# A change to a kernel

A Trainium2 kernel in raw Bass. Each change is traced through the code before it is run; then its result is given, and at the end why.

## The inputs

From the reference program:

~~~python
D_MODEL = 1024
BATCH = 1
SEQ = 128
DEPTH = 2
DEC_BATCH = 1
DEC_SEQ = 1024
PAST_LEN = 128
GRID_W = 64
HEAD_DIM = 64
ROPE_PAIRS = HEAD_DIM // 4
ROPE_THETA = 10000.0
Q_BLOCK = 128
EPS = 1e-6
DA_HEADS = 4
DA_VDIM = 2 * HEAD_DIM
DA_QK_W = DA_HEADS * 2 * HEAD_DIM
DA_W = DA_HEADS * DA_VDIM
ML_HEADS = 4
ML_DIM = 128
ML_W = ML_HEADS * ML_DIM
ML_CHUNK = 128
N_GATES = 2 * 2 * ML_HEADS
EVEN_WIDTHS = (DA_QK_W, DA_QK_W, DA_W, ML_W, ML_W, ML_W, ML_W, N_GATES)
EVEN_IN = 2 * DA_QK_W + DA_W + 4 * ML_W + N_GATES
MIX_W = DA_W + ML_W
GQA_Q_HEADS = 16
GQA_KV_HEADS = 4
GQA_GROUP = GQA_Q_HEADS // GQA_KV_HEADS
ODD_WIDTHS = (GQA_Q_HEADS * HEAD_DIM, GQA_KV_HEADS * HEAD_DIM, GQA_KV_HEADS * HEAD_DIM)
ODD_IN = (GQA_Q_HEADS + 2 * GQA_KV_HEADS) * HEAD_DIM
D_FF = -(-8 * D_MODEL // (3 * 256)) * 256
N_EVEN = (DEPTH + 1) // 2
N_ODD = DEPTH // 2
F32 = jnp.float32
kernel_name = 'hybrid_flow_diffattn_mlstm_gqa_step'
~~~

The reference program's inputs, by name, type and shape:

~~~text
x_prompt: float32 [1, 128, 1024]
x_sample: float32 [1, 1024, 1024]
c: float32 [1, 1024]
cache_da_k: float32 [1, 1, 128, 4, 2, 64]
cache_da_v: float32 [1, 1, 128, 4, 128]
state_mlstm_C: float32 [1, 1, 2, 4, 128, 128]
state_mlstm_n: float32 [1, 1, 2, 4, 128]
state_mlstm_m: float32 [1, 1, 2, 4]
cache_gqa_k: float32 [1, 1, 128, 4, 64]
cache_gqa_v: float32 [1, 1, 128, 4, 64]
c_ctx: float32 [1024]
norm1: float32 [2, 1024]
norm2: float32 [2, 1024]
w_mod: float32 [2, 1024, 6144]
b_mod: float32 [2, 6144]
w_in_even: float32 [1, 1024, 3600]
b_gate_even: float32 [1, 2, 2, 4]
qk_gain_even: float32 [1, 2, 2, 64]
lam_even: float32 [1, 4, 64]
da_norm_even: float32 [1, 128]
ml_norm_even: float32 [1, 128]
w_out_even: float32 [1, 1024, 1024]
w_in_odd: float32 [1, 1024, 1536]
qk_gain_odd: float32 [1, 2, 64]
w_out_odd: float32 [1, 1024, 1024]
w_ffn_in: float32 [2, 1024, 5632]
w_ffn_out: float32 [2, 2816, 1024]
~~~

## The kernel

This version passes the check below. Parts that the changes do not touch are left out, as marked.

~~~python
from contextlib import ExitStack
import numpy as np
import concourse.bass as bass
from concourse import mybir
F32 = mybir.dt.float32
F32R = mybir.dt.float32r
ACT = mybir.ActivationFunctionType
ALU = mybir.AluOpType
AX = mybir.AxisListType
P = 128
D = 1024
KB = D // P
NT = 9
NL = NT - 1
# ... lines 15 to 30 left out
_SIZES = [("ident", P), ("mask_fwd", P), ("mask_bwd", P), ("cos", NL * 32), ("sin", NL * 32),
# ... lines 32 to 47 left out
class Program:
# ... lines 49 to 91 left out
    def load_parameters(self):
# ... lines 93 to 95 left out
        with ExitStack() as s:
            prod = self.sb(s, "lam_products", [P, 2, HD])
            dots = self.sb(s, "lam_dots", [P, 2])
            exps = self.sb(s, "lam_exps", [P, 2])
            with nc.Block() as block:
# ... lines 101 to 104 left out
                def _(act):
# ... lines 106 to 108 left out
                    nc.scalar.activation(exps[:], dots[:], ACT.Exp).then_inc(silu, 1)
                @block.vector
                def _(dve):
# ... lines 112 to 117 left out
                    link(nc.vector.tensor_tensor(self.map_weight[:, 1:2], exps[:, 1:2], exps[:, 0:1], ALU.subtract))
# ... lines 119 to 124 left out
    def modulation(self):
# ... lines 126 to 129 left out
        w_hi_done, w_lo_done, product, row_read, turned, own, split, acc_read = (
            self.sem("mod_" + x) for x in ("w_hi", "w_lo", "product", "row_read", "turned", "vector", "cond_split", "acc_read"))
        with ExitStack() as s:
# ... lines 133 to 147 left out
            with nc.Block() as block:
                @block.sync
                def _(sync):
                    def body(layer, c, parity, again):
                        for h in range(2):
                            n = (layer * MOD_CHUNKS + c) * 2 + h
                            slot = 2 * parity + h
                            if again:
                                sync.wait_ge(w_lo_done, n - 3)
                            sync.dma_start(raw[:, slot], w_mod[layer, c, h]).then_inc(loaded[slot], 16)
                    over_chunks(sync, body)
                @block.scalar
                def _(act):
                    def body(layer, c, parity, again):
                        chunk = layer * MOD_CHUNKS + c
                        for h in range(2):
                            slot = 2 * parity + h
                            act.wait_ge(loaded[slot], (c - parity) * 8 + (layer * (MOD_CHUNKS // 2) + 1) * 16)
                            if again:
                                act.wait_ge(product, chunk - 1)
                            nc.scalar.activation(hi[:, slot], raw[:, slot], ACT.Copy).then_inc(w_hi_done, 1)
                    over_chunks(act, body)
                @block.vector
                def _(dve):
# ... lines 172 to 175 left out
                    def body(layer, c, parity, again):
                        chunk = layer * MOD_CHUNKS + c
                        for h in range(2):
                            slot = 2 * parity + h
                            dve.wait_ge(w_hi_done, chunk * 2 + h + 1)
                            nc.vector.tensor_tensor(lo[:, slot], raw[:, slot], hi[:, slot].bitcast(F32), ALU.subtract).then_inc(w_lo_done, 1)
                        dve.wait_ge(product, chunk + 1)
# ... lines 183 to 204 left out
                def _(pe):
                    pe.wait_ge(split, 2)
                    def turn(chunk, c, parity):
                        pe.wait_ge(row_read, chunk + 1)
                        for b in range(4):
                            out = acc[:, bass.ds(c * 4 + b, 1), :].rearrange("p a c -> p (a c)")
                            mm = nc.tensor.matmul(out, row[:, parity, b * P:(b + 1) * P], self.ident[0:4, 0:4], start=True, stop=True)
                        mm.then_inc(turned, 1)
                    def body(layer, c, parity, again):
# ... lines 214 to 216 left out
                        for k in range(KB):
                            if k % 4 == 0:
                                pe.wait_ge(w_lo_done, chunk * 2 + k // 4 + 1)
                            slot, cols = 2 * parity + k // 4, slice((k % 4) * 512, (k % 4 + 1) * 512)
                            for part in ((hi, lo) if k == 0 else (lo, hi)):
                                if part is hi:
                                    mm = nc.tensor.matmul(rbank[:, parity], cond[:, k], hi[:, slot, cols], start=(k == 0), stop=(k == KB - 1))
                                else:
                                    nc.tensor.matmul(rbank[0:2, parity], cond[:, k, 0:2], lo[:, slot, cols], start=False, stop=False,
                                                     skip_group_check=True)
                        mm.then_inc(product, 1)
                        turn(chunk, c, parity)
# ... lines 229 to 236 left out
    def norm(self, layer, which):
# ... lines 238 to 249 left out
        NB, NH = 4, 3
# ... lines 251 to 327 left out
    def project(self, weights, chunks, out=None, gates=False, residual=None, normed=()):
# ... lines 329 to 333 left out
        OB = NT if out is not None else 2
# ... lines 335 to 340 left out
        def over_chunks(eng, body):
            body(0, 0, False)
            if chunks > 1:
                body(1, 1, False)
            if chunks // 2 > 1:
                with eng.Fori(1, chunks // 2) as i:
                    body(i * 2, 0, True)
                    body(i * 2 + 1, 1, True)
            if chunks > 2 and chunks % 2:
                body(chunks - 1, 0, True)
        with ExitStack() as s:
# ... lines 352 to 368 left out
            with nc.Block() as block:
                @block.sync
                def _(sync):
# ... lines 372 to 380 left out
                    def body(c, parity, again):
                        last = isinstance(c, int) and c == chunks - 1
                        if not last:
# ... lines 384 to 386 left out
                        if out is not None:
                            for t in range(NT):
                                if not (isinstance(c, int) and c < len(normed)):
                                    sync.wait_ge(tile_read, c * NT + t + 1)
                                elif t == 0:
                                    sync.wait_ge(gained, c * NT + 1)
                                else:
                                    sync.wait_ge(roped, c * NL + t)
                                sync.dma_start(out[c, t], ob[:, t]).then_inc(stored[t], 16)
                    over_chunks(sync, body)
                    if out is not None:
                        for i in range(OB):
                            sync.wait_ge(stored[i], 16 * chunks)
                @block.scalar
                def _(act):
# ... lines 402 to 410 left out
                    def body(c, parity, again):
                        fixed = isinstance(c, int)
                        if not (fixed and c == chunks - 1):
# ... lines 414 to 425 left out
                def _(pool):
# ... lines 427 to 437 left out
                    def body(c, parity, again):
                        fixed = isinstance(c, int)
                        if not (fixed and c == chunks - 1):
# ... lines 441 to 453 left out
                def _(pe):
# ... lines 455 to 464 left out
                    def body(c, parity, again):
# ... lines 466 to 468 left out
                        for t in range(NT):
                            if t >= 3:
                                pe.wait_ge(tile_read, c * NT + t - 2)
                            elif not (isinstance(c, int) and c == 0):
# ... lines 473 to 485 left out
                def _(dve):
# ... lines 487 to 508 left out
                    def rotary(c, t):
# ... lines 510 to 517 left out
                        if c + t > 1:
                            dve.wait_ge(roped, c * NL + t - 1)
# ... lines 520 to 525 left out
                    def body(c, parity, again):
# ... lines 527 to 538 left out
                        for t in range(NT):
# ... lines 540 to 542 left out
                            else:
                                cols = slice(c * 512, (c + 1) * 512)
                                slot = (c * NT + t) % OB
                                if not fresh or t >= OB:
                                    dve.wait_ge(gated, c * NT + t - OB + 1)
                                nc.vector.tensor_tensor(ob[:, slot], bank[:, t % 3],
                                                        residual["gate"][:, 0 if t == 0 else 1, cols], ALU.mult).then_inc(tile_read, 1)
                                dve.wait_ge(tile_read, c * NT + t + 1)
                                nc.vector.tensor_tensor(self.x[:, t, cols], self.x[:, t, cols], ob[:, slot],
                                                        ALU.add).then_inc(gated, 1)
                    over_chunks(dve, body)
                    if gates:
                        dve.wait_ge(tile_done, chunks * NT + 1)
# ... lines 556 to 558 left out
    def feed_forward(self, layer, gate_rows):
# ... lines 560 to 573 left out
        with ExitStack() as s:
# ... lines 575 to 585 left out
            with nc.Block() as block:
                @block.sync
                def _(sync):
# ... lines 589 to 592 left out
                    def body(g, first, last):
                        for j, (u, nxt) in enumerate(TURN[:2] if last else TURN):
# ... lines 595 to 598 left out
                def _(act):
                    def make(n_loads, slot, u):
                        act.wait_ge(loaded[slot], 16 * n_loads)
                        nc.scalar.activation(hi[:, u], raw[:, slot], ACT.Copy).then_inc(hi_done, 1)
                    for u in range(4):
                        make(u // RAW + 1, u % RAW, u)
                    def body(g, first, last):
                        def turn(j):
                            u, nxt = TURN[j]
                            if nxt:
                                act.wait_ge(up_sum if u % 2 else gate_sum, g * 2 + u // 2 + 1)
                            elif not first:
                                act.wait_ge(y_sum, g * 18)
                            make(g * (UNITS // RAW) + (4 + j) // RAW + 1, (4 + j) % RAW, u)
                        turn(0)
                        turn(1)
                        for b in range(2):
# ... lines 616 to 621 left out
                            if not last:
                                turn(2 + 2 * b)
                                turn(3 + 2 * b)
                    over_groups(act, body)
                @block.gpsimd
                def _(pool):
                    def make(n, slot, u):
                        pool.wait_ge(hi_done, n)
                        pool.tensor_tensor(lo[:, u], raw[:, slot], hi[:, u].bitcast(F32), ALU.subtract).then_inc(lo_done, 1)
                    def add(g, m):
                        t, half = m // 2, m % 2
                        pool.wait_ge(y_read, g * 18 + m + 1)
                        cols = slice(half * 512, (half + 1) * 512)
# ... lines 635 to 637 left out
                    def body(g, first, last):
                        for j, (u, nxt) in enumerate(TURN[:2] if last else TURN):
# ... lines 640 to 646 left out
                def _(pe):
# ... lines 648 to 664 left out
                    def body(g, first, last):
# ... lines 666 to 671 left out
                        if not last:
# ... lines 673 to 675 left out
                        for m in range(18):
                            t, half = m // 2, m % 2
                            cols = slice(half * 512, (half + 1) * 512)
# ... lines 679 to 681 left out
                            for b in range(2):
                                nc.tensor.matmul(ybank[:, half], hid_hi[:, b, mine], hi[:, 4 + b, cols], start=(b == 0), stop=False)
                                nc.tensor.matmul(ybank[:, half], hid_hi[:, b, mine], lo[:, 4 + b, cols], start=False, stop=False)
                                mm = nc.tensor.matmul(ybank[:, half], hid_lo[:, b, mine], hi[:, 4 + b, cols], start=False, stop=(b == 1))
# ... lines 686 to 689 left out
                def _(dve):
                    def body(g, first, last):
# ... lines 692 to 703 left out
                        for m in range(18):
                            t, half = m // 2, m % 2
# ... lines 706 to 708 left out
                            nc.vector.tensor_tensor(y[:, m % YB], ybank[:, half], gate_rows[:, 0 if t == 0 else 1, half * 512:half * 512 + 512],
# ... lines 710 to 799 left out
    def differential_queries(self, src, keys, values):
        nc = self.nc
        M = 4
# ... lines 803 to 805 left out
        s_done, reduced, m_done, e_done = (self.sem("da_" + x) for x in ("scores", "chunk_min", "minus_max", "exps"))
        summed, scaled, weighted, mixed = (self.sem("da_" + x) for x in ("sums", "scaled", "weighted", "mixed"))
        pt_turned, pt_hi, pt_lo, pv_done = (self.sem("da_" + x) for x in ("p_turned", "p_hi", "p_lo", "pv"))
        o_low_part, o_read, squared, o_reduced, averaged, o_steps, normed, on_turned, on_hi, on_lo = (self.sem("da_" + x) for x in
            ("o_low_part", "o_read", "o_squared", "o_reduced", "o_averaged", "o_steps", "o_normed", "o_turned", "o_hi", "o_lo"))
        class Unit:
            def __init__(self, t, h, ctx):
                self.t, self.h, self.ctx = t, h, ctx
                self.groups, self.blocks = (1, 1) if ctx else (3, 3)
                self.chunks, self.width = (1, P) if ctx else (3, CW)
# ... lines 816 to 818 left out
                self.tr = self.n if ctx else (t - 1) * (3 * M) + (M + 3 * h)
                self.ring = h if ctx else M + 3 * h
                self.slot = h % 2
        def step_units(t, h, kind):
# ... lines 823 to 831 left out
            else:
                nxt = None if kind == "last" else Unit(t + 1, 0, False)
            return x, back(x), back(back(x)), nxt
        def over_steps(eng, step):
# ... lines 836 to 839 left out
            with eng.Fori(2, NL) as t:
                for h in range(M):
                    step(*step_units(t, h, "latent"))
            for h in range(M):
                step(*step_units(NL, h, "last"))
            step(None, Unit(NL, M - 1, False), Unit(NL, M - 2, False), None)
            step(None, None, Unit(NL, M - 1, False), None)
        with ExitStack() as s2:
# ... lines 848 to 862 left out
            sbank = self.ps(s2, "score_banks", [P, 4, 512])
# ... lines 864 to 866 left out
            def probs(x, m):
                return first_map[:, x.slot] if m == 0 else second_map[:]
            def ends_tile(w):
                return w is not None and w.h == M - 1
            def turns_tile(w):
                return w is not None and w.h == 0 and not w.ctx
            with nc.Block() as block:
# ... lines 874 to 887 left out
                def _(pool):
                    def row_sum(x, m):
                        sum_, parts = total[:, x.slot, m:m + 1], sums[:, x.slot, m]
                        pool.wait_ge(e_done, x.s + x.chunks * (m + 1))
# ... lines 892 to 914 left out
                    def step(x, v, w, nxt):
                        if x is not None:
                            mine = probs(x, 0)[:, 0:x.chunks * x.width]
                            scale = row_sum(x, 0)
                            pool.tensor_tensor(mine, mine, scale.broadcast_to([P, x.chunks * x.width]), ALU.mult).then_inc(scaled, 1)
                            scale = row_sum(x, 1)
                            pool.tensor_tensor(scale, scale, self.map_weight[:, 1:2], ALU.mult).then_inc(weighted, 1)
                        if ends_tile(w):
# ... lines 923 to 925 left out
                def _(pe):
# ... lines 927 to 935 left out
                    def scores(x, n):
                        if n == 0:
                            pe.wait_ge(q_lo, x.n + 1)
                        if not (x.ctx and x.h < 2):
                            pe.wait_ge(e_done, x.s + (n - 3))
                        m, c = n // x.chunks, n % x.chunks
                        these = keys[:, 2 * x.h + m, 0:1, :] if x.ctx else keys[:, 2 * x.h + m, 1 + 3 * c:4 + 3 * c, :]
                        these = these.rearrange("p b k -> p (b k)")
                        out = sbank[:, (x.bank + n) % 4, 0:x.width]
                        nc.tensor.matmul(out, qT_hi[:, x.slot, m], these, start=True, stop=False)
                        nc.tensor.matmul(out, qT_lo[:, x.slot, m], these, start=False, stop=True).then_inc(s_done, 1)
                    def turn(v, i):
                        if v is None or i >= v.groups:
                            return
                        if i == 0:
                            pe.wait_ge(mixed, v.n + 1)
                        if not (v.ctx and v.h < 2):
                            pe.wait_ge(pt_lo, v.tr + (i - 1))
                        for b in range(v.blocks):
                            k = i * v.blocks + b
                            mm = nc.tensor.transpose(tbank[:, (v.ring + i) % 2, b * P:(b + 1) * P],
                                                     first_map[:, v.slot, k * P:(k + 1) * P], self.ident)
                        mm.then_inc(pt_turned, 1)
                    def product(w, i):
                        if w is None or i >= w.groups:
                            return
                        pe.wait_ge(pt_lo, w.tr + (i + 1))
                        if i == 0 and not (w.ctx and w.h == 0):
                            pe.wait_ge(o_read, w.n)
                        for b in range(w.blocks):
                            block, ring, cols = 0 if w.ctx else 1 + 3 * i + b, (w.ring + i) % 3, slice(b * P, (b + 1) * P)
                            end = i == w.groups - 1 and b == w.blocks - 1
                            out = obank[:, 0:2 * P]
                            nc.tensor.matmul(out, pT_hi[:, ring, cols], values[:, block, w.h], start=(i == 0 and b == 0), stop=False)
                            mm = nc.tensor.matmul(out, pT_lo[:, ring, cols], values[:, block, w.h], start=False, stop=end)
                        mm.then_inc(pv_done, 1)
# ... lines 972 to 974 left out
                            mm = nc.tensor.transpose(qbank[:, i], on[:, i], self.ident)
                        mm.then_inc(on_turned, 1)
                    def score_chunks(x, first, end, nxt):
                        if x is None:
                            return
                        for n in range(first, end):
                            if n < 2 * x.chunks:
                                scores(x, n)
# ... lines 983 to 998 stand in the diff
                            if nxt is not None:
                                pe.wait_ge(q_lo, nxt.n + 1)
                            turn_tile(w.t - 1)
                    turn_queries(Unit(0, 0, True), None)
                    scores(Unit(0, 0, True), 0)
                    over_steps(pe, step)
                    turn_tile(NL)
                @block.scalar
                def _(act):
                    def queries_hi(x):
                        act.wait_ge(q_turned, x.n + 1)
                        nc.scalar.activation(qT_hi[:, x.slot], qbank[:, 0:2], ACT.Copy).then_inc(q_hi, 1)
                    def exps(x, m, v):
                        act.wait_ge(m_done, x.n * 2 + (m + 1))
                        if m == 0 and v is not None and not (v.ctx and v.h == 0):
                            act.wait_ge(pt_turned, v.tr)
                        if m == 1 and v is not None:
                            act.wait_ge(mixed, v.n + 1)
                        for c in range(x.chunks):
                            w = x.width
                            nc.scalar.activation(probs(x, m)[:, c * w:(c + 1) * w], sbank[:, (x.bank + m * x.chunks + c) % 4, 0:w], ACT.Exp,
                                                 bias=nb[:, m:m + 1], scale=-1.0,
                                                 accum_out=sums[:, x.slot, m, c:c + 1]).then_inc(e_done, 1)
                    def probs_hi(v, i):
                        if v is None or i >= v.groups:
                            return
                        act.wait_ge(pt_turned, v.tr + (i + 1))
                        if not (v.ctx and v.h < 3):
                            act.wait_ge(pv_done, v.tr + (i - 2))
                        w = v.blocks * P
                        nc.scalar.activation(pT_hi[:, (v.ring + i) % 3, 0:w], tbank[:, (v.ring + i) % 2, 0:w], ACT.Copy).then_inc(pt_hi, 1)
                    def output_low_part(w):
                        act.wait_ge(pv_done, w.tr + w.groups)
                        if not (w.ctx and w.h == 0):
                            act.wait_ge(o_read, w.n)
                        nc.scalar.activation(low_part[:], obank[:, P:2 * P], ACT.Copy).then_inc(o_low_part, 1)
                    def tile_hi(t):
                        act.wait_ge(on_turned, t + 1)
                        cols = slice(t * P, (t + 1) * P) if isinstance(t, int) else bass.ds(t * P, P)
                        nc.scalar.activation(self.hi[:, 0:M, cols], qbank[:], ACT.Copy).then_inc(on_hi, 1)
                    def step(x, v, w, nxt):
                        if x is not None:
                            exps(x, 0, v)
# ... lines 1042 to 1051 stand in the diff
                            tile_hi(w.t - 1)
                    queries_hi(Unit(0, 0, True))
                    over_steps(act, step)
                    tile_hi(NL)
                @block.vector
                def _(dve):
                    def queries_lo(x):
                        dve.wait_ge(q_hi, x.n + 1)
                        nc.vector.tensor_tensor(qT_lo[:, x.slot], qbank[:, 0:2], qT_hi[:, x.slot].bitcast(F32), ALU.subtract).then_inc(q_lo, 1)
                    def maximum(x, m, v):
                        ch = x.chunks
                        for c in range(ch):
                            n = m * ch + c
                            dve.wait_ge(s_done, x.s + (n + 1))
                            nc.vector.tensor_reduce(low[:, m, c:c + 1], sbank[:, (x.bank + n) % 4, 0:x.width], AX.X, ALU.min).then_inc(reduced, 1)
                        dve.wait_ge(reduced, x.s + (m + 1) * ch)
                        if v is not None:
                            dve.wait_ge(e_done, x.s - v.chunks * (1 - m))
                        nc.vector.tensor_reduce(nb[:, m:m + 1], low[:, m, 0:ch], AX.X, ALU.min).then_inc(m_done, 1)
                    def mix(v):
                        dve.wait_ge(scaled, v.n + 1)
                        dve.wait_ge(weighted, v.n + 1)
                        cols = slice(0, v.chunks * v.width)
                        nc.vector.scalar_tensor_tensor(out=first_map[:, v.slot, cols], in0=second_map[:, cols], scalar=total[:, v.slot, 1:2],
                                                       in1=first_map[:, v.slot, cols], op0=ALU.mult, op1=ALU.add).then_inc(mixed, 1)
                    def probs_lo(v, i):
                        if v is None or i >= v.groups:
                            return
                        dve.wait_ge(pt_hi, v.tr + (i + 1))
                        ring, w = (v.ring + i) % 3, v.blocks * P
                        nc.vector.tensor_tensor(pT_lo[:, ring, 0:w], tbank[:, (v.ring + i) % 2, 0:w], pT_hi[:, ring, 0:w].bitcast(F32),
                                                ALU.subtract).then_inc(pt_lo, 1)
                    def take_output(w):
                        dve.wait_ge(o_low_part, w.n + 1)
                        if w.h == 0 and not w.ctx:
                            dve.wait_ge(on_turned, w.t)
                        nc.vector.tensor_tensor(on[:, w.h], obank[:, 0:P], low_part[:], ALU.add).then_inc(o_read, 1)
                    def mean_squares(t):
                        dve.wait_ge(squared, t + 1)
                        nc.vector.tensor_reduce(st[:, 0], on2[:], AX.X, ALU.add).then_inc(o_reduced, 1)
                        dve.wait_ge(o_reduced, t + 1)
                        nc.vector.tensor_scalar(st[:, 1], st[:, 0], 1.0 / P, EPS, ALU.mult, ALU.add).then_inc(averaged, 1)
                    def tile_lo(t):
                        dve.wait_ge(on_hi, t + 1)
                        cols = slice(t * P, (t + 1) * P) if isinstance(t, int) else bass.ds(t * P, P)
                        nc.vector.tensor_tensor(self.lo[:, 0:M, cols], qbank[:], self.hi[:, 0:M, cols].bitcast(F32), ALU.subtract).then_inc(on_lo, 1)
# ... lines 1098 to 1103 stand in the diff
                            mix(v)
                        probs_lo(w, 2)
                        if nxt is not None:
                            queries_lo(nxt)
                        if x is not None:
                            maximum(x, 1, v)
                        if turns_tile(w):
# ... lines 1111 to 1120 stand in the diff
        M = 4
        NB = NT
        CW = 3 * P
        q_loaded = [self.sem(f"q_loaded{g}") for g in range(M)]
        q_turned, q_hi, q_lo = (self.sem("gq_" + x) for x in ("turned", "hi", "lo"))
        s_done, reduced, m_done, e_done = (self.sem("gq_" + x) for x in ("scores", "chunk_min", "minus_max", "exps"))
        summed, scaled = (self.sem("gq_" + x) for x in ("sums", "scaled"))
        pt_turned, pt_hi, pt_lo, pv_done = (self.sem("gq_" + x) for x in ("p_turned", "p_hi", "p_lo", "pv"))
        o_low_part, o_read, o_hi, o_lo = (self.sem("gq_" + x) for x in ("o_low_part", "o_read", "o_hi", "o_lo"))
        class Unit:
            def __init__(self, t, g, ctx):
                self.t, self.g, self.ctx = t, g, ctx
                self.blocks = 1 if ctx else NB
                self.chunks, self.width = (1, P) if ctx else (3, CW)
# ... lines 1135 to 1137 left out
                self.tr = self.n if ctx else (t - 1) * (M * NB) + (M + NB * g)
                self.ring = g if ctx else M + NB * g
                self.sums = self.n * M if ctx else (t - 1) * (3 * M * M) + (M * M + 3 * M * g)
                self.slot = g % 2
        def step_units(t, g, kind):
# ... lines 1143 to 1151 left out
            else:
                nxt = None if kind == "last" else Unit(t + 1, 0, False)
            return x, back(x), back(back(x)), nxt
        def over_steps(eng, step):
# ... lines 1156 to 1159 left out
            with eng.Fori(2, NL) as t:
                for g in range(M):
                    step(*step_units(t, g, "latent"))
            for g in range(M):
                step(*step_units(NL, g, "last"))
            step(None, Unit(NL, M - 1, False), Unit(NL, M - 2, False), None)
            step(None, None, Unit(NL, M - 1, False), None)
        with ExitStack() as s2:
# ... lines 1168 to 1170 left out
            probs = self.sb(s2, "probs", [P, 2, M, NB * P])
# ... lines 1172 to 1179 left out
            sbank = self.ps(s2, "score_banks", [P, 4, 512])
# ... lines 1181 to 1184 left out
            with nc.Block() as block:
# ... lines 1186 to 1199 left out
                def _(pool):
                    def scale(x, m):
                        mine, sum_ = probs[:, x.slot, m, 0:x.blocks * P], total[:, x.slot, m:m + 1]
                        parts = sums[:, x.slot, m]
                        pool.wait_ge(e_done, x.s + x.chunks * (m + 1))
# ... lines 1205 to 1214 left out
                        pool.tensor_tensor(mine, mine, sum_.broadcast_to([P, x.blocks * P]), ALU.mult).then_inc(scaled, 1)
# ... lines 1216 to 1230 left out
                def _(pe):
# ... lines 1232 to 1240 left out
                    def scores(x, n):
                        if n == 0:
                            pe.wait_ge(q_lo, x.n + 1)
                        if not (x.ctx and x.g == 0):
                            pe.wait_ge(e_done, x.s + (n - 3))
                        m, c = n // x.chunks, n % x.chunks
                        these = keys[:, x.g, 0:1, :] if x.ctx else keys[:, x.g, 1 + 3 * c:4 + 3 * c, :]
                        these = these.rearrange("p b k -> p (b k)")
                        out = sbank[:, n % 4, 0:x.width]
                        nc.tensor.matmul(out, qT_hi[:, x.slot, m], these, start=True, stop=False)
                        nc.tensor.matmul(out, qT_lo[:, x.slot, m], these, start=False, stop=True).then_inc(s_done, 1)
                    def bank_free(v, i):
# ... lines 1253 to 1259 stand in the diff
                            if nxt is not None:
                                pe.wait_ge(q_lo, nxt.n + 1)
                        bank_free(v, i)
                        for m in range(M):
                            mm = nc.tensor.transpose(tbank[:, (v.ring + i) % 3, m * P:(m + 1) * P],
# ... lines 1265 to 1271 stand in the diff
                            pe.wait_ge(o_read, v.n)
                        block, ring = 0 if v.ctx else 1 + i, (v.ring + i) % 4
# ... lines 1274 to 1325 stand in the diff
                @block.scalar
                def _(act):
# ... lines 1328 to 1340 stand in the diff
                        if v is None or i >= v.blocks:
                            return
                        act.wait_ge(pt_turned, v.tr + (i + 1))
                        if not v.ctx:
                            act.wait_ge(pv_done, v.tr + (i - 3))
                        nc.scalar.activation(pT_hi[:, (v.ring + i) % 4], tbank[:, (v.ring + i) % 3], ACT.Copy).then_inc(pt_hi, 1)
                    def output_low_part(w):
                        act.wait_ge(pv_done, w.tr + w.blocks)
                        if not (w.ctx and w.g == 0):
# ... lines 1350 to 1376 stand in the diff
                def _(dve):
                    def queries_lo(x, v):
                        dve.wait_ge(q_hi, x.n + 1)
                        hi, lo = (b[:, x.slot].rearrange("p m q -> p (m q)") for b in (qT_hi, qT_lo))
                        nc.vector.tensor_tensor(lo, queries_bank(v), hi.bitcast(F32), ALU.subtract).then_inc(q_lo, 1)
                    def maximum(x, m, v):
                        i, ch = m % 2, x.chunks
                        for c in range(ch):
                            n = m * ch + c
                            dve.wait_ge(s_done, x.s + (n + 1))
                            nc.vector.tensor_reduce(low[:, i, c:c + 1], sbank[:, n % 4, 0:x.width], AX.X, ALU.min).then_inc(reduced, 1)
# ... lines 1388 to 1390 left out
                        elif m == 0 and v is not None:
                            dve.wait_ge(e_done, x.s - v.chunks)
                        nc.vector.tensor_reduce(nb[:, i:i + 1], low[:, i, 0:ch], AX.X, ALU.min).then_inc(m_done, 1)
                    def probs_lo(v, i):
                        if v is None or i >= v.blocks:
                            return
                        dve.wait_ge(pt_hi, v.tr + (i + 1))
                        ring = (v.ring + i) % 4
                        nc.vector.tensor_tensor(pT_lo[:, ring], tbank[:, (v.ring + i) % 3], pT_hi[:, ring].bitcast(F32), ALU.subtract).then_inc(pt_lo, 1)
                    def take_output(w):
                        dve.wait_ge(o_low_part, w.n + 1)
                        if not (w.ctx and w.g == 0):
                            dve.wait_ge(o_lo, w.n)
                        nc.vector.tensor_tensor(oT[0:HD], obank[0:HD, 0:M:2], low_part[:, 0:M:2], ALU.add)
                        nc.vector.tensor_tensor(oT[HD:P], obank[0:HD, 1:M:2], low_part[:, 1:M:2], ALU.add).then_inc(o_read, 1)
                    def step(x, v, w, nxt):
# ... lines 1407 to 1410 left out
                        probs_lo(w, 6)
                        if x is not None:
                            maximum(x, 1, v)
                        if nxt is not None:
                            queries_lo(nxt, v)
                        probs_lo(w, 7)
                        probs_lo(w, 8)
                        if x is not None:
# ... lines 1419 to 1430 stand in the diff
        nc = self.nc
        R = 36
        padded, turned, own, act_own, cols_turned, cols_read, stored, row_zero = (
            self.sem("mg_" + x) for x in ("padded", "turned", "vector", "scalar", "cols_turned", "cols_read", "stored", "row_zero"))
        NQ = 6
        with ExitStack() as s:
            gp = self.sb(s, "gates_padded", [P, NT, 2, R])
            gi = self.sb(s, "gate_i", [R, TOK])
# ... lines 1439 to 1448 left out
            with nc.Block() as block:
                @block.vector
                def _(dve):
# ... lines 1452 to 1454 left out
                    for d in range(2):
                        for k in range(2):
                            last = nc.vector.tensor_copy(gp[:, :, k, 32 * d:32 * d + 4], g[:, :, d, k])
                            if d and k:
                                last.then_inc(padded, 1)
# ... lines 1460 to 1486 left out
                    for p, step in sets:
                        last = P - 1 if step > 0 else 0
# ... lines 1489 to 1495 left out
                        link(nc.vector.tensor_tensor(tiles(ws), tiles(a), over(tiles(r)[:, :, last:last + 1]), ALU.subtract))
                        link(nc.vector.tensor_tensor(tiles(dec), over(mp[p, :, None]), over(tiles(r)[:, :, last:last + 1]), ALU.subtract))
# ... lines 1498 to 1504 left out
                def _(act):
                    act.wait_ge(own, self.n_abs)
                    nc.scalar.activation(ef[:], ef[:], ACT.Exp).then_inc(act_own, 1)
# ... lines 1508 to 1510 left out
                    for p in (slice(0, 4), slice(32, 36)):
                        nc.scalar.activation(row[p, 2:NQ], row[p, 2:NQ], ACT.Exp).then_inc(act_own, 1)
# ... lines 1513 to 1535 left out
    def mlstm(self, src):
# ... lines 1537 to 1549 left out
        with ExitStack() as s2:
# ... lines 1551 to 1555 left out
            with nc.Block() as block:
# ... lines 1557 to 1573 left out
                def _(pe):
                    def scores(t):
                        pe.wait_ge(q_read, t + 1)
                        pe.wait_ge(k_read, t + 1)
                        if t >= 2:
                            pe.wait_ge(s_read, t - 1)
                        for h in range(H):
                            cols = slice(h * P, (h + 1) * P)
                            mm = nc.tensor.matmul(sb_[:, t % 2, cols], kT[:, t % 2, cols], qT[:, t, cols], start=True, stop=True)
                        mm.then_inc(scored, 1)
                    for t in range(NT):
# ... lines 1585 to 1593 left out
                        if t > 0:
                            scores(t - 1)
                    scores(NT - 1)
# ... lines 1597 to 1617 left out
        with ExitStack() as s2:
# ... lines 1619 to 1639 left out
            with nc.Block() as block:
# ... lines 1641 to 1712 left out
                def _(act):
                    def body(n, d, tile, first):
                        act.wait_ge(arg_done, n + 1)
                        for h in range(H):
                            cols = slice(h * P, (h + 1) * P)
                            nc.scalar.activation(wt[:, d, cols], arg[:, d, cols], ACT.Exp, bias=col[:, d, A, h:h + 1]).then_inc(w_done, 1)
# ... lines 1719 to 1885 left out
def layout(i):
# ... lines 1887 to 1892 left out
    tok = np.arange(NL * P)
    freqs = np.float32(10000.0) ** (-np.arange(16, dtype=np.float32) / np.float32(16))
    ang = np.stack([(tok // 64).astype(np.float32)[:, None] * freqs, (tok % 64).astype(np.float32)[:, None] * freqs], axis=1)
    for name, v in (("cos", np.cos(ang)), ("sin", np.sin(ang))):
        cols[name] = v.reshape(NL, P, 32).transpose(1, 0, 2).reshape(P, -1)
# ... lines 1898 to 1950 left out
~~~

## The check

Each version is built for the chip and then run in the instruction-level simulator with its race detector on. The run must end, and the outputs must be finite and agree with the reference within bounds. A version can fail by a data race, a semaphore race, a deadlock, NaN or inf, wrong values, a read of memory that it has not written, or a refusal by the build. The simulator fills memory that was never written with NaN and refuses most reads of bytes that still belong to an earlier tile.

## Change 1, to the kernel above

~~~diff
--- before.py
+++ after.py
@@ -983,16 +983,17 @@
                             elif nxt is not None:
                                 scores(nxt, 0)
                     def step(x, v, w, nxt):
-                        if x is not None:
-                            score_chunks(x, 1, x.chunks + 1, nxt)
+                        half = x.chunks if x is not None else 0
+                        score_chunks(x, 1, half + 1, nxt)
                         turn(w, 2)
                         if nxt is not None:
                             turn_queries(nxt, w.t if w is not None and w.h == 1 and not w.ctx else None)
                         product(w, 0)
+                        score_chunks(x, half + 1, half + 2, nxt)
                         product(w, 1)
+                        score_chunks(x, half + 2, half + 3, nxt) if half > 1 else None
                         product(w, 2)
-                        if x is not None:
-                            score_chunks(x, x.chunks + 1, 2 * x.chunks + 1, nxt)
+                        score_chunks(x, half + 3, 2 * half + 1, nxt) if half > 1 else None
                         turn(v, 0)
                         turn(v, 1)
                         if turns_tile(w):
@@ -1042,10 +1043,10 @@
                         probs_hi(w, 2)
                         if nxt is not None:
                             queries_hi(nxt)
+                        if x is not None:
+                            exps(x, 1, v)
                         if w is not None:
                             output_low_part(w)
-                        if x is not None:
-                            exps(x, 1, v)
                         probs_hi(v, 0)
                         probs_hi(v, 1)
                         if turns_tile(w):
@@ -1098,6 +1099,8 @@
                     def step(x, v, w, nxt):
                         if x is not None:
                             maximum(x, 0, v)
+                        if turns_tile(w):
+                            mean_squares(w.t - 1)
                         probs_lo(w, 0)
                         probs_lo(w, 1)
                         if v is not None:
@@ -1111,10 +1114,9 @@
                             tile_lo(w.t - 1)
                         if w is not None:
                             take_output(w)
-                        if ends_tile(w):
-                            mean_squares(w.t)
                     queries_lo(Unit(0, 0, True))
                     over_steps(dve, step)
+                    mean_squares(NL)
                     tile_lo(NL)
     def grouped_queries(self, src, keys, values):
         nc = self.nc
@@ -1253,7 +1255,7 @@
                         if v is not None and not (v.ctx and v.g < 3):
                             pe.wait_ge(pt_lo, v.tr + (i - 2))
                     def turn(v, i, nxt):
-                        if i >= v.blocks:
+                        if v is None or i >= v.blocks:
                             return
                         if i == 0:
                             pe.wait_ge(scaled, v.heads + M)
@@ -1265,7 +1267,7 @@
                                                      probs[:, v.slot, m, i * P:(i + 1) * P], self.ident)
                         mm.then_inc(pt_turned, 1)
                     def product(v, i):
-                        if i >= v.blocks:
+                        if v is None or i >= v.blocks:
                             return
                         pe.wait_ge(pt_lo, v.tr + (i + 1))
                         if i == 0 and not (v.ctx and v.g == 0):
@@ -1274,52 +1276,47 @@
                         out = obank[:].rearrange("p m q -> p (m q)")
                         nc.tensor.matmul(out, values[:, block, v.g], pT_hi[:, ring], start=(i == 0), stop=False)
                         nc.tensor.matmul(out, values[:, block, v.g], pT_lo[:, ring], start=False, stop=(i == v.blocks - 1)).then_inc(pv_done, 1)
-                    def score_chunks(x, m, nxt, last=False):
-                        if x is None:
+                    def next_scores(x, m, i, nxt):
+                        if x is None or (x.ctx and i < 2):
                             return
-                        n = x.chunks * (m + 1)
-                        for k in ([n] if last else range(x.chunks * m + 1, n)):
-                            if k < M * x.chunks:
-                                scores(x, k)
-                            elif nxt is not None:
-                                scores(nxt, 0)
+                        n = m + 1 if x.ctx else 3 * m + 1 + i
+                        if n < M * x.chunks:
+                            scores(x, n)
+                        elif nxt is not None:
+                            scores(nxt, 0)
                     def step(x, v, w, nxt):
-                        score_chunks(x, 0, nxt)
-                        score_chunks(x, 0, nxt, last=True)
-                        if w is not None:
-                            product(w, 3)
-                            turn(w, 7, None)
-                            product(w, 4)
-                            turn(w, 8, None)
-                        score_chunks(x, 1, nxt)
+                        turn(w, 4, None)
+                        next_scores(x, 0, 0, nxt)
+                        turn(w, 5, None)
+                        next_scores(x, 0, 1, nxt)
+                        product(w, 0)
+                        turn(w, 6, None)
+                        next_scores(x, 0, 2, nxt)
+                        product(w, 1)
+                        product(w, 2)
+                        turn(w, 7, None)
+                        next_scores(x, 1, 0, nxt)
+                        turn(w, 8, None)
+                        next_scores(x, 1, 1, nxt)
                         if nxt is not None:
                             turn_queries(nxt, v)
-                        score_chunks(x, 1, nxt, last=True)
-                        if w is not None:
-                            product(w, 5)
-                        if v is not None:
-                            turn(v, 0, nxt)
-                        if w is not None:
-                            product(w, 6)
-                            product(w, 7)
-                        if v is not None:
-                            turn(v, 1, None)
-                        score_chunks(x, 2, nxt)
-                        score_chunks(x, 2, nxt, last=True)
-                        if w is not None:
-                            product(w, 8)
-                        if v is not None:
-                            turn(v, 2, None)
-                            turn(v, 3, None)
-                        score_chunks(x, 3, nxt)
-                        score_chunks(x, 3, nxt, last=True)
-                        if v is not None:
-                            product(v, 0)
-                            turn(v, 4, None)
-                            product(v, 1)
-                            turn(v, 5, None)
-                            product(v, 2)
-                            turn(v, 6, None)
+                        product(w, 3)
+                        product(w, 4)
+                        next_scores(x, 1, 2, nxt)
+                        product(w, 5)
+                        turn(v, 0, nxt)
+                        next_scores(x, 2, 0, nxt)
+                        turn(v, 1, None)
+                        next_scores(x, 2, 1, nxt)
+                        product(w, 6)
+                        next_scores(x, 2, 2, nxt)
+                        product(w, 7)
+                        turn(v, 2, None)
+                        next_scores(x, 3, 0, nxt)
+                        turn(v, 3, None)
+                        next_scores(x, 3, 1, nxt)
+                        product(w, 8)
+                        next_scores(x, 3, 2, nxt)
                     turn_queries(Unit(0, 0, True), None)
                     scores(Unit(0, 0, True), 0)
                     over_steps(pe, step)
@@ -1328,13 +1325,13 @@
                     def queries_hi(x, v):
                         act.wait_ge(q_turned, x.n + 1)
                         nc.scalar.activation(qT_hi[:, x.slot].rearrange("p m q -> p (m q)"), queries_bank(v), ACT.Copy).then_inc(q_hi, 1)
-                    def exps(x, m, v):
+                    def exps(x, m, w):
                         act.wait_ge(m_done, x.heads + m + 1)
-                        if m == 0 and v is not None and not (v.ctx and v.g == 0):
-                            act.wait_ge(pt_turned, v.tr)
                         for c in range(x.chunks):
-                            w = x.width
-                            nc.scalar.activation(probs[:, x.slot, m, c * w:(c + 1) * w], sbank[:, (m * x.chunks + c) % 4, 0:w], ACT.Exp,
+                            if m == 0 and w is not None:
+                                act.wait_ge(pt_turned, w.tr + (1 if w.ctx else 3 * c + 3))
+                            nc.scalar.activation(probs[:, x.slot, m, c * x.width:(c + 1) * x.width],
+                                                 sbank[:, (m * x.chunks + c) % 4, 0:x.width], ACT.Exp,
                                                  bias=nb[:, m % 2:m % 2 + 1], scale=-1.0,
                                                  accum_out=sums[:, x.slot, m, c:c + 1]).then_inc(e_done, 1)
                     def probs_hi(v, i):
@@ -1350,27 +1347,27 @@
                             act.wait_ge(o_read, w.n)
                         nc.scalar.activation(low_part[:], obank[HD:P], ACT.Copy).then_inc(o_low_part, 1)
                     def step(x, v, w, nxt):
+                        probs_hi(w, 4)
+                        probs_hi(w, 5)
+                        probs_hi(w, 6)
                         if x is not None:
-                            exps(x, 0, v)
+                            exps(x, 0, w)
                         probs_hi(w, 7)
                         probs_hi(w, 8)
                         if nxt is not None:
                             queries_hi(nxt, v)
                         if x is not None:
-                            exps(x, 1, v)
+                            exps(x, 1, w)
                         probs_hi(v, 0)
                         probs_hi(v, 1)
                         if x is not None:
-                            exps(x, 2, v)
+                            exps(x, 2, w)
                         probs_hi(v, 2)
+                        probs_hi(v, 3)
                         if w is not None:
                             output_low_part(w)
-                        probs_hi(v, 3)
                         if x is not None:
-                            exps(x, 3, v)
-                        probs_hi(v, 4)
-                        probs_hi(v, 5)
-                        probs_hi(v, 6)
+                            exps(x, 3, w)
                     queries_hi(Unit(0, 0, True), None)
                     over_steps(act, step)
                 @block.vector
@@ -1419,12 +1416,12 @@
                             maximum(x, 2, v)
                         probs_lo(v, 0)
                         probs_lo(v, 1)
-                        if w is not None:
-                            take_output(w)
                         if x is not None:
                             maximum(x, 3, v)
                         probs_lo(v, 2)
                         probs_lo(v, 3)
+                        if w is not None:
+                            take_output(w)
                     queries_lo(Unit(0, 0, True), None)
                     over_steps(dve, step)
     def mlstm_gates(self):
~~~

### Trace

1. The hunks in order.
 - Differential PE step: `half` replaces `x.chunks`; score chunks are spread between `product(w, 0..2)`. This touches `sbank`, `obank`, `e_done`, `pv_done`.
 - Differential ACT: `exps(x, 1, v)` moves before `output_low_part(w)`.
 - Differential DVE: `mean_squares` moves from the end of a `w.h == 3` step to the start of the next step, plus one call after the loop. This touches `st`, `on2`, `squared`, `averaged`.
 - Grouped PE: None guards in `turn` and `product`; `next_scores` replaces `score_chunks`; turns 4-6 and products 0-2 move from v's step to w's step.
 - Grouped ACT: `exps` waits per chunk on w's turns; `probs_hi` 4-6 move to w; `output_low_part` follows `probs_hi(v, 3)`.
 - Grouped DVE: `take_output` moves to the step's end.

2. Differential score coverage. Latent, half = 3: ranges 1..3, 4, 5, 6, where 6 is `scores(nxt, 0)`. Context, half = 1: n = 1, then n = 2, which is nxt's 0, and the two conditional calls are skipped. x None gives half = 0 and every call returns. Each chunk is issued once, and nxt's chunk follows `turn_queries(nxt...)`.

3. Can the new score positions stall? n=3 waits `e_done` x.s+0, n=4 x.s+1, n=5 x.s+2, nxt x.s+3. The last three are met by `exps(x, 0)`, which needs scores 0-2 and `pt_turned` v.tr. That count includes `turn(w, 2)`, issued after n=3 and before product 0. `product(w, 0)` needs `pt_lo` w.tr+1 and the previous unit's `o_read`. `maximum(x, 1)` needs chunks 3-5, all issued before `product(w, 2)`. No circle appears. `sbank` and `obank` are separate tensors, so score groups do not clear the open product group's bits.

4. ACT's `exps(x, 1, v)` needs `m_done` and `mixed` v.n+1. DVE does `mix(v)` and `maximum(x, 1, v)` before `take_output(w)`, so neither needs the later `output_low_part`. The write to `second_map` stays behind `mixed`, and `low_part` stays behind `o_read` w.n. This move closes.

5. `mean_squares` index. After w=(0,3) comes w=(1,0), which calls t=0; after (1,3) comes (2,0), calling t=1; inside the loop (t,0) occurs at h=2 and calls t-1. The last in-step call, at w=(8,0), is 7, then `mean_squares(NL)` is 8. All nine occur once, ascending.

6. Could that delay lock Pool? Pool at the tile's end needs the average from DVE; DVE first runs `maximum(x', 0)`. That needs x' scores 0-2 and old exps, from PE and ACT work that needs only scaling done before Pool's tile work. `mix(v')` uses sums that Pool made in the preceding step, ahead of `ends_tile`. `squared` needs `o_read` from the preceding `take_output`. The body in lines 892-914 is left out, but nothing printed makes it need DVE work after the new call. `turn_tile(w.t-1)` comes at the end of PE's step, and `take_output` still waits `on_turned`.

7. Grouped score coverage. Latent: n = 3m+1+i runs 1..11, then (3,2) gives 12, so nxt's 0. Context: only i=2, n = 1, 2, 3, then nxt's 0. Banks: 12 % 4 = 0 and 4 % 4 = 0, matching nxt's chunk 0. nxt's chunk follows `turn_queries` in both kinds.

8. First third of a latent grouped step. PE: turn 4 (`pt_lo` w.tr+2), n=1, turn 5 (+3), n=2, product 0, turn 6 (+4), n=3 (`e_done` x.s), products 1 and 2. The preceding step supplied four lo parts through `probs_lo(v, 3)`. ACT's hi 4, 5, 6 wait `pv_done` w.tr+1, +2, +3, which are products 0, 1, 2; none of these needs an exp of x. `product(w, 0)` waits `o_read` w.n from the preceding `take_output`.

9. Is `probs` overwritten early? x and w share a slot. Chunk c of head 0 covers blocks 3c..3c+2; its wait is `w.tr + 3c + 3`, so 3, 6, 9 turns. Every turn reads all four heads, and heads 1-3 follow the wait for 9 on the same queue. For context w the wait is tr+1, its only turn, made in the preceding step. Pool's scaling of w finished before `turn(w, 0)`, through `scaled`, which also covers `sums`.

10. Does waiting for 9 lock? Turn 7 needs `pt_lo` w.tr+5. n=4 needs `e_done` x.s+1, whose exp's own wait asks for only three turns, and hi 6 before it on ACT needs turn 6, issued before n=4. Turn 8 needs lo 5, from hi 5, already before exps on ACT. n=5 needs x.s+2, which needs six turns. The third exp needs turn 8, issued already. DVE's lines 1407-1410 are left out; lo 4 and 5 can stand before or after `maximum(x, 0)` without a circle, as that maximum needs only scores 0-2 and older exps.

11. `turn_queries(nxt, v)` now precedes products 3 and 4, and ACT's hi 7 and hi 8 need those (`pv_done` w.tr+4, +5). Might its unseen wait require lo 7? DVE issues `queries_lo` before `probs_lo(w, 7)`, and PE's `turn(v, 0, nxt)` waits `q_lo`; a need for lo 7 would already have locked the old version. Lo 6 is the most it can need, and that needs only product 2. The order of all `tbank` turns around the queries is unchanged: 4-8, queries, then v's 0-3.

12. Rest of the step. n=6 needs exps 3. Turn (v,0) needs `q_lo`, reached once products 3 and 4 let hi 7, hi 8 and `queries_hi` run. n=7, 8, 9 need exps 4, 5, 6, from `exps(x, 1)`. hi(v,0) and hi(v,1) need products 5 and 6, the latter after n=8. `exps(x, 2)` then allows n=10 and n=11 (7, 8). Turn (v,3) needs lo(v,0), which DVE does before `maximum(x, 3)`. hi(v,3) needs product 8, issued after n=11. Then come `output_low_part(w)`, `exps(x, 3)`, and nxt's chunk at x.s+9, already met by `exps(x, 2)`.

13. Moved `take_output`: `maximum(x, 3)` and lo(v,2), lo(v,3) do not need it. lo(v,3) needs product 8, which waits for nothing of it. `obank` is next started in the following step under `o_read` w.n. Pool's output work for w may wait longer, but x's exps and v's turns do not need x's scaling in this step.

14. Ring and ends. pT slot (ring+i)%4: for the first latent v, tr = 4, hi 0..3 wait products 1..4, the fourth being context unit 3's product early in the same step. Steps with x, v or w None are covered by `if v is None or i >= v.blocks`, by `next_scores` and by the existing guards; the last w's turns 4-8 and its products all run in the final step. No new operand or allocation arises.

15. No fault was found. The riskiest new access is ACT's early write of `probs[:, x.slot, 0]` while w is still being turned; `act.wait_ge(pt_turned, w.tr + (1 if w.ctx else 3 * c + 3))` closes it. The remaining risk lies in unseen Pool and `turn_queries` waits. The forecast is a pass.

Verdict before the run: it passes the check (chance of passing: 90 in 100).

### Result

The version passed the check.

## Why change 1 passed

A near version deadlocked:

~~~text
DeadlockException: Deadlock detected!
simulate(): machine quiescent with 41 timeline(s) still parked — deadlock:
  core 0 I-12903: parked on SemWait { wait: SyncWait { sync_type: semaphore, id: 188, ant_name: Some("ml_pt_done_88"), wait_mode: sem_ge_imm, wait_value: Some(43), wait_reg: None }, receive_overhead_ns: 35 }
  core 0 I-13693: parked on SemWait { wait: SyncWait { sync_type: semaphore, id: 188, ant_name: Some("ml_pt_done_88"), wait_mode: sem_ge_imm, wait_value: Some(41), wait_reg: None }, receive_overhead_ns: 29 }
[cut]
~~~

From that version to this one:

~~~diff
--- before.py
+++ after.py
@@ -1326,11 +1326,11 @@
                         act.wait_ge(q_turned, x.n + 1)
                         nc.scalar.activation(qT_hi[:, x.slot].rearrange("p m q -> p (m q)"), queries_bank(v), ACT.Copy).then_inc(q_hi, 1)
-                    def exps(x, m, v):
+                    def exps(x, m, w):
                         act.wait_ge(m_done, x.heads + m + 1)
-                        if m == 0 and v is not None and not (v.ctx and v.g == 0):
-                            act.wait_ge(pt_turned, v.tr)
                         for c in range(x.chunks):
-                            w = x.width
-                            nc.scalar.activation(probs[:, x.slot, m, c * w:(c + 1) * w], sbank[:, (m * x.chunks + c) % 4, 0:w], ACT.Exp,
+                            if m == 0 and w is not None:
+                                act.wait_ge(pt_turned, w.tr + (1 if w.ctx else 3 * c + 3))
+                            nc.scalar.activation(probs[:, x.slot, m, c * x.width:(c + 1) * x.width],
+                                                 sbank[:, (m * x.chunks + c) % 4, 0:x.width], ACT.Exp,
                                                  bias=nb[:, m % 2:m % 2 + 1], scale=-1.0,
                                                  accum_out=sums[:, x.slot, m, c:c + 1]).then_inc(e_done, 1)
@@ -1352,5 +1352,5 @@
                         probs_hi(w, 6)
                         if x is not None:
-                            exps(x, 0, v)
+                            exps(x, 0, w)
                         probs_hi(w, 7)
                         probs_hi(w, 8)
@@ -1358,9 +1358,9 @@
                             queries_hi(nxt, v)
                         if x is not None:
-                            exps(x, 1, v)
+                            exps(x, 1, w)
                         probs_hi(v, 0)
                         probs_hi(v, 1)
                         if x is not None:
-                            exps(x, 2, v)
+                            exps(x, 2, w)
                         probs_hi(v, 2)
                         probs_hi(v, 3)
@@ -1368,5 +1368,5 @@
                             output_low_part(w)
                         if x is not None:
-                            exps(x, 3, v)
+                            exps(x, 3, w)
                     queries_hi(Unit(0, 0, True), None)
                     over_steps(act, step)
~~~

The easiest place to break is ACT's first exponential of a latent grouped unit, because turns 4 to 8 of w now run in the same step as x's scores. `act.wait_ge(pt_turned, w.tr + (1 if w.ctx else 3 * c + 3))` asks only for the turns whose `probs` blocks chunk c overwrites: 3, 6, then 9.

The near version waited once for `v.tr`, all nine turns of w. Take x=(1,2), w=(1,0), v=(1,1): w.tr is 4 and v.tr is 13. PE has made 12 turns after `turn(w, 7, None)`. It then meets `next_scores(x, 1, 0, nxt)`, n=4, which waits for `e_done` x.s+1. That is x's first exponential, and ACT holds it until turn 13. Turn 13 is `turn(w, 8, None)`, which stands behind n=4 on PE. The wait circle is closed.

In the passing version chunk 0 needs count 7, chunk 1 count 10 and chunk 2 count 13. n=5 needs only the second exponential, and turn 8 is already ahead of it.

The shown message lists waits for 43 and 41 on one semaphore, id 188, under the name `ml_pt_done_88`. The counts fit `e_done` at this unit: four context units give 16 exponentials and latent units 0 and 1 give 24, so x.s is 40. PE's n=4 then waits for 41, and Pool's first `scale` of x waits for 43. The mLSTM name would be an older name of a reused id, which the printed lines do not show, and the message is cut before any wait on `pt_turned`; that half of the circle is read from the code. The rule is the code's own: a wait must not need an increment queued behind its dependant.

The trace in hindsight. The forecast was right. Step 10 decided it, with step 9 giving the counts: n=4 needs one exponential whose own wait asks for three turns, n=5 two whose waits ask for up to six, and turn 8 stands before n=5. That is the margin the near version lacked. Step 6 rested on the left-out Pool body, step 10 on unseen DVE lines, and step 11 inferred the unseen wait of `turn_queries` from the old order. The pass settles those doubts for the simulator's run only; a run on the chip is not run.

To carry over. When part of a unit's consumption moves into a later step, recheck each whole-unit wait that guards reuse of its slot: count the increments already issued on the producing queue before the instruction that depends on the waiter, and do the same for each chunk if the wait is split.
